# A change to a kernel

A Trainium2 kernel in Tile for eight cores. Each change is traced through the code before it is run; then its result is given, and at the end why.

## The inputs

From the reference program:

~~~python
D_MODEL = 1024
BATCH = 1
SEQ = 512
DEPTH = 2
HEAD_DIM = 64
A_Q_HEADS = 8
A_KV_HEADS = 2
A_GROUP = A_Q_HEADS // A_KV_HEADS
A_WINDOW = 128
A_BLOCK = 128
B_HEADS = 8
GRID_W = 64
NA_KH = 8
NA_KW = 16
RET_HEADS = 8
RET_DK = D_MODEL // RET_HEADS
RET_DV = 2 * D_MODEL // RET_HEADS
RET_CHUNK = 128
D_FF = 4 * D_MODEL
N_EVEN = (DEPTH + 1) // 2
N_ODD = DEPTH // 2
EVEN_SPLITS = (A_Q_HEADS * HEAD_DIM, A_KV_HEADS * HEAD_DIM, A_KV_HEADS * HEAD_DIM,
               B_HEADS * HEAD_DIM, B_HEADS * HEAD_DIM, B_HEADS * HEAD_DIM)
EVEN_IN = sum(EVEN_SPLITS)
EVEN_MIX = (A_Q_HEADS + B_HEADS) * HEAD_DIM
ODD_SPLITS = (RET_HEADS * RET_DK, RET_HEADS * RET_DK, RET_HEADS * RET_DV, RET_HEADS * RET_DV)
ODD_IN = sum(ODD_SPLITS)
ODD_MIX = RET_HEADS * RET_DV
RMS_EPS = 1e-6
GN_EPS = 1e-5
kernel_name = 'hybrid_swa_natten_retention_encoder'
_drawn_inputs = setup_float32
def setup_float32(seed: int = 0) -> dict:
    key = jax.random.key(0)
    ks = jax.random.split(key, 20)
    f32 = jnp.float32
    def nrm(k, shape, scale):
        return jax.random.normal(k, shape, f32) * scale
    def gain(k, shape):
        return 1.0 + 0.02 * jax.random.normal(k, shape, f32)
    hr = jnp.arange(RET_HEADS, dtype=f32)
    gamma = 1.0 - 2.0 ** (-5.0 - hr)
    base_logit = jnp.log(gamma) - jnp.log1p(-gamma)
    return {
        'x': nrm(ks[0], (BATCH, SEQ, D_MODEL), 1.0),
        'attn_norm_e': gain(ks[1], (N_EVEN, D_MODEL)),
        'w_in_e': nrm(ks[2], (N_EVEN, D_MODEL, EVEN_IN), D_MODEL ** -0.5),
        'q_norm_a': gain(ks[3], (N_EVEN, HEAD_DIM)),
        'k_norm_a': gain(ks[4], (N_EVEN, HEAD_DIM)),
        'sink_a': nrm(ks[5], (N_EVEN, A_Q_HEADS), 0.5),
        'q_norm_b': gain(ks[6], (N_EVEN, HEAD_DIM)),
        'k_norm_b': gain(ks[7], (N_EVEN, HEAD_DIM)),
        'rpb_b': nrm(ks[8], (N_EVEN, B_HEADS, 2 * NA_KH - 1, 2 * NA_KW - 1), 0.02),
        'w_out_e': nrm(ks[9], (N_EVEN, EVEN_MIX, D_MODEL), EVEN_MIX ** -0.5),
        'ret_norm_o': gain(ks[10], (N_ODD, D_MODEL)),
        'w_in_o': nrm(ks[11], (N_ODD, D_MODEL, ODD_IN), D_MODEL ** -0.5),
        'decay_fwd_o': base_logit[None] + nrm(ks[12], (N_ODD, RET_HEADS), 0.05),
        'decay_bwd_o': base_logit[None] + nrm(ks[13], (N_ODD, RET_HEADS), 0.05),
        'ret_gn_o': gain(ks[14], (N_ODD, ODD_MIX)),
        'w_out_o': nrm(ks[15], (N_ODD, ODD_MIX, D_MODEL), ODD_MIX ** -0.5),
        'mlp_norm': gain(ks[16], (DEPTH, D_MODEL)),
        'w_mlp_in': nrm(ks[17], (DEPTH, D_MODEL, D_FF), D_MODEL ** -0.5),
        'w_mlp_out': nrm(ks[18], (DEPTH, D_FF, D_MODEL), D_FF ** -0.5),
    }
def setup_float32(seed=0):
    import zlib
    import numpy as np
    out = dict(_drawn_inputs(seed))
    spreads = {}
    factors = {'attn_norm_e': 6.672,
     'q_norm_a': 8.0,
     'k_norm_a': 8.0,
     'sink_a': 8.0,
     'q_norm_b': 8.0,
     'k_norm_b': 8.0,
     'rpb_b': 8.0,
     'ret_norm_o': 3.334,
     'ret_gn_o': 22.415,
     'mlp_norm': 7.427}
    for name, (base, spread) in spreads.items():
        noise = np.random.default_rng([zlib.crc32(name.encode()), seed]).standard_normal(out[name].shape)
        drawn = base * np.exp(spread * noise) if base else spread * noise
        out[name] = __import__('jax').numpy.asarray(drawn.astype(out[name].dtype))
    for name, factor in factors.items():
        out[name] = (out[name] * factor).astype(out[name].dtype)
    return out
def setup_inputs():
    return {k: jnp.asarray(v).astype(jnp.bfloat16) for k, v in setup_float32(0).items()}
~~~

## The kernel

This version passes the check below. Parts that the changes do not touch are left out, as marked.

~~~python
import math
import ml_dtypes
import numpy as np
import concourse.bass as bass
from concourse import mybir
BF = mybir.dt.bfloat16
FH = mybir.dt.float16
F32 = mybir.dt.float32
AF = mybir.ActivationFunctionType
OP = mybir.AluOpType
AX = mybir.AxisListType
GROUP = [list(range(8))]
NEG = -1e30
def input_shard_spec():
    c = ("core_a", "core_b", "hbm")
    return {
        "sink_a": (None, c),
        "rpb_b": (None, c, None, None),
        "decay_fwd_o": (None, c),
        "decay_bwd_o": (None, c),
        "ret_gn_o": (None, c),
        "w_mlp_in": (None, None, c),
        "w_mlp_out": (None, c, None),
        "w_out_o": (None, c, None),
    }
def _tables():
    p = np.arange(128)[:, None]
    rel = np.arange(384)[None, :] - 128 - p
    alibi = np.stack([np.where(np.abs(rel) <= 128, -(2.0 ** -(h + 1)) * np.abs(rel), NEG) for h in range(8)])
    cl = (127 - np.arange(128)) % 16
    masks = []
    for t, w0 in enumerate((0, 8, 24, 32)):
        c = 16 * t + cl
        cs = np.clip(c - 8, 0, 48)
        kc = w0 + np.arange(32)
        ok = (kc[None] >= cs[:, None]) & (kc[None] < cs[:, None] + 16)
        masks.append(np.broadcast_to(np.where(ok, 0.0, NEG)[:, None, :], (128, 8, 32)))
    masks = np.stack(masks, 1).reshape(128, 1024)
    return alibi.astype(ml_dtypes.bfloat16), masks.astype(ml_dtypes.bfloat16)
W0 = (0, 8, 24, 32)
WOFF = (16, 8, 8, 0)
def kernel(tc, ins, outs):
# ... lines 43 to 46 left out
    rp_d = nc.dram_tensor("rp_scratch", [15, 16, 48], BF)
    x = ins["x"][0]
    out = outs[0][0]
    def after(dma, ins):
        info = mybir.DependencyInfo(mybir.DependencyClass.Sync, mybir.DependencyReason.DATA)
        tc.add_manual_dep(dma.ins, ins.ins.name, info, reason="pace the weight loads")
    sb = tc.sbuf_pool(name="sb", bufs=1)
    wk = tc.sbuf_pool(name="wk", bufs=2)
# ... lines 55 to 57 left out
    with sb as sb, wk as wk, pmm as pmm, ptp as ptp, pac as pac:
        T = lambda shape, dt, name: sb.tile(shape, dt, name=name)
        early_ctx = tc.sbuf_pool(name="early", bufs=1)
        early = early_ctx.__enter__()
        TE = lambda shape, dt, name: early.tile(shape, dt, name=name)
        mm = lambda: pmm.tile([128, 512], F32, name="mm")
        acc512 = lambda: pac.tile([128, 512], F32, name="ac")
        acc_tile = lambda: acc512()[:, 0:256].rearrange("p (k t) -> p k t", t=32)
        V, S, P, G = nc.vector, nc.scalar, nc.tensor, nc.gpsimd
        act = S.activation
        xs = TE([128, 4, 1024], BF, "xs")
        def load_x(n, eng):
            eng.dma_start(out=xs[:, n, :], in_=x[n * 128:(n + 1) * 128, :])
# ... lines 71 to 75 left out
        gsB = T([26, 128], BF, "gsB")
# ... lines 77 to 80 left out
        S.dma_start(out=gsA[:], in_=fold("attn_norm_e"))
# ... lines 82 to 84 left out
        ident, flip, blk, o1024, o256, identh = (sq128(FH if nm == "identh" else BF, nm)[:] for nm in ("ident", "flip", "blk", "o1024", "o256", "identh"))
# ... lines 86 to 89 left out
        G.dma_start(out=rps[:, 16:47], in_=ins["rpb_b"][0, 0])
# ... lines 91 to 93 left out
        kA = TE([128, 512], FH, "kA")
# ... lines 95 to 97 left out
        vA = TE([128, 4, 128], BF, "vA")
# ... lines 99 to 101 left out
        wrp = TE([128, 8, 48], BF, "wrp")
        base = rp_d[:, :, :]
        win = TE([128, 8, 384], BF, "win")
        w_in = ins["w_in_e"][0].rearrange("(k p) n -> p k n", p=128)
        kv = (pid >> 2) * 64
        def load_win(c):
            for i, off in list(enumerate((pid * 64, 768 + pid * 64, 512 + kv, 1280 + pid * 64, 640 + kv, 1792 + pid * 64)))[2 * c:2 * c + 2]:
                nc.sync.dma_start(out=win[:, :, i * 64:(i + 1) * 64], in_=w_in[:, :, bass.ds(off, 64)])
        load_win(0)
        rwin = bass.AP(rps[:].tensor, rps[:].offset, [rps[:].ap[0], [1, 16], [1, 48]])
        nc.sync.dma_start(out=rp_d[:, :, :], in_=rwin)
        load_win(1)
        load_win(2)
        ali = TE([128, 384], BF, "ali")
        nc.sync.dma_start(out=ali[:], in_=alibi_d[bass.ds(pid, 1), :, :].rearrange("o p n -> (o p) n"))
        nc.sync.dma_start(out=scal[:, 0:1], in_=ins["sink_a"][0:1, 0:1].partition_broadcast(128))
        msk = TE([128, 4, 8, 32], BF, "msk")
        nc.sync.dma_start(out=msk[:], in_=masks_d[:, :].rearrange("p (t r c) -> p t r c", t=4, r=8))
        src = bass.AP(base.tensor, 0, [[48, 128], [768, 8], [1, 48]])
        wrp_dma = nc.sync.dma_start(out=wrp[:], in_=src)
        xo = TE([64, 1024], BF, "xo")
        nc.sync.dma_start(out=xo[:], in_=x[bass.ds(pid * 64, 64), :])
        for i, nm in ((1, "decay_fwd_o"), (2, "decay_bwd_o")):
            nc.sync.dma_start(out=scal[:, i:i + 1], in_=ins[nm][0:1, 0:1].partition_broadcast(128))
        for r0, nr, nm in ((0, 8, "ret_norm_o"), (8, 16, "mlp_norm"), (24, 2, "ret_gn_o")):
            nc.sync.dma_start(out=gsB[r0:r0 + nr, :], in_=fold(nm))
        wo = T([128, 8, 1024], BF, "wo")
        w_oe = ins["w_out_e"][0].rearrange("(g r p) n -> g p r n", g=2, p=64)
# ... lines 130 to 133 left out
        def load_mlp(l, w12):
            w1v = w12[:, 0:4, :].rearrange("p a (b n) -> p (a b) n", n=512)
            w2v = w12[:, 4:8, :]
            w1[l] = w1v
            w2[l] = w2v
            s1 = ins["w_mlp_in"][l].rearrange("(k p) n -> p k n", p=128)
            s2 = ins["w_mlp_out"][l].rearrange("(k p) n -> p k n", p=128)
            return [
                *(nc.sync.dma_start(out=w1v[:, 4 * i:4 * i + 4], in_=s1[:, 4 * i:4 * i + 4]) for i in range(2)),
                *(nc.sync.dma_start(out=w2v[:, 2 * i:2 * i + 2], in_=s2[:, 2 * i:2 * i + 2]) for i in range(2)),
            ]
        load_w0 = load_mlp(0, sb.tile([128, 8, 1024], BF, name="w12a", tag="w12a"))
        wio_b = T([128, 8, 768], BF, "wio")
        w_io = ins["w_in_o"][0].rearrange("(k p) n -> p k n", p=128)
        woo = T([128, 2, 1024], BF, "woo")
        def load_wio(c0, n, off):
            return nc.sync.dma_start(out=wio_b[:, :, c0:c0 + n], in_=w_io[:, :, bass.ds(off, n)])
        load0 = [
# ... lines 152 to 160 left out
        orcm = T([128, 2, 8, 32], BF, "orcm")
        orc = [orcm[:, h] for h in range(2)]
        xg = [[T([128, 8, 32], FH if a == 1 else BF, f"xg{a}{h}") for h in range(2)] for a in range(2)]
        xga = [[T([128, 8, 8, 32], FH if a == 1 else BF, f"xga{a}{h}") for h in range(2)] for a in range(2)]
# ... lines 165 to 167 left out
        C = Ctx()
        def open_cc(shared):
            C.ctx = tc.collective(replica_groups=GROUP, shared_outs=shared, sems=20)
            C.cc = C.ctx.__enter__()
            C.sems = list(C.cc.sems)
        def close_cc():
            C.ctx.__exit__(None, None, None)
        open_cc([s[:] for s in (*prec, orcm, *xga[0], *xga[1])])
        def a2a(dst, src, pat):
            s = C.sems.pop(0)
            inc = C.cc.remote_dma_broadcast_einops(dst, src, remote_sem=s, rearrange=pat)
            C.cc.wait_inc(s, inc, acquire=[dst])
        def gather(dst, src, pat):
            s = C.sems.pop(0)
            inc = C.cc.remote_dma_broadcast_einops(dst, src, remote_sem=s, repeat=pat)
            C.cc.wait_inc(s, inc, acquire=[dst])
# ... lines 184 to 192 left out
        one = T([128, 128], BF, "one")[:]
# ... lines 194 to 205 left out
        gq = T([128, 1], F32, "gq")[:]
        gcol = T([128, 26], F32, "gcol")
        def gains(stage, n, dst, mul=1.0):
            gps = ptp.tile([128, 64], BF, name="tp")
            P.transpose(gps[:, 0:n], stage[:], ident[0:n, 0:n])
            V.tensor_scalar(dst[:], gps[:, 0:n], mul, None, op0=OP.mult)
# ... lines 212 to 214 left out
        E = T([128, 4], F32, "E")
        dE = TE([128, 4, 128], BF, "dE")
        gA = gcA[:].unsqueeze(2).to_broadcast([128, 8, 128])
        def x_sq(n):
            junk = wk.tile([128, 1024], BF, name="junk", bufs=1)
            act(junk[:], xs[:, n, :], AF.Square, accum_out=ss[:, n:n + 1])
        def x_eps(hh):
            ns = slice(2 * hh, 2 * hh + 2)
            G.tensor_scalar(E[:, ns], ss[:, ns], 1e-6 / 1024 / 256, 1e-12 / 256, op0=OP.mult, op1=OP.add)
            for n in (2 * hh, 2 * hh + 1):
                V.tensor_scalar(dE[:, n, :], ident, E[:, n:n + 1], None, op0=OP.mult)
        def msk_add(ts):
            for t in ts:
                G.tensor_tensor(msk[:, t], wrp[:, :, WOFF[t]:WOFF[t] + 32], msk[:, t], OP.add)
        def e_bcast(ps, n, stop):
            P.matmul(ps, one, dE[:, n, :], start=True, stop=stop, skip_group_check=True)
        qT = TE([128, 512], FH, "qT")
        vT = TE([128, 512], BF, "vT")
        hs = lambda hh: slice(256 * hh, 256 * hh + 256)
        pq = [[None, None], [None, None]]
        for b, hh in ((0, 0), (1, 0), (1, 1), (0, 1)):
            pq[b][hh] = mm()[:, 0:256]
        sqs, rqs = {}, {}
        def MM(b, hh, k0=0, k1=8):
            for k in range(k0, k1):
                P.matmul(pq[b][hh], win[:, k, b * 128:(b + 1) * 128], xT[:, k, hs(hh)], start=k == 0, stop=k == 7, skip_group_check=True)
        def SQ(b, hh):
            sqs[b, hh] = wk.tile([128, 256], BF, name="qsq")
            act(sqs[b, hh][:], pq[b][hh], AF.Square)
        def SS(hh, bs):
            if hh not in rqs:
                rqs[hh] = (wk.tile([128, 2, 256], F32, name="rq"), {})
            ms = ptp.tile([128, len(bs), 256], F32, name="tp")
            for i, b in enumerate(bs):
                for c in range(2):
                    e_bcast(ms[:, i, 128 * c:128 * c + 128], 2 * hh + c, False)
                P.matmul(ms[:, i], blk, sqs[b, hh][:], start=False, stop=True, skip_group_check=True)
            rqs[hh][1][bs] = ms
        def LE(hh, bs):
            rq = rqs[hh][0][:, bs[0]:bs[-1] + 1]
            act(rq, rqs[hh][1][bs][:], AF.Ln)
            act(rq, rq, AF.Exp, scale=-0.5)
        def FQ(hh):
            V.scalar_tensor_tensor(qT[:, hs(hh)], pq[0][hh], gq, rqs[hh][0][:, 0, :], OP.mult, OP.mult)
        def FA(hh):
            V.tensor_tensor(kA[0:64, hs(hh)], pq[1][hh][0:64], rqs[hh][0][0:64, 1, :], OP.mult)
        def FB(hh):
            V.tensor_tensor(kB[64:128, hs(hh)], pq[1][hh][64:128], rqs[hh][0][64:128, 1, :], OP.mult)
        vps = acc512()
        def warm(n, ps=None):
            ps = mm()[:, 0:128] if ps is None else ps[:, 0:128]
            for _ in range(n):
                P.matmul(ps, ident, ident, start=True, stop=True)
        sk, lam, l1 = (T([128, 2], F32, nm) for nm in ("sk", "lam", "l1"))
        nlb = T([128, 1], F32, "nlb")
        def decay1():
            V.tensor_copy(sk[:], scal[:, 1:3])
            V.scalar_tensor_tensor(l1[:], sk[:], -1.0, sk[:], OP.mult, OP.max)
            V.tensor_scalar(lam[:], sk[:], 0.0, None, op0=OP.min)
            act(l1[:], l1[:], AF.Exp, scale=-1.0)
            act(l1[:], l1[:], AF.Ln, bias=1.0)
        def decay2():
            V.tensor_tensor(lam[:], lam[:], l1[:], OP.subtract)
            V.tensor_scalar(nlb[:], lam[:, 1:2], -1.0, None, op0=OP.mult)
        def MV(hh, k0, k1):
            for k in range(k0, k1):
                P.matmul(vps[:, hs(hh)], win[:, k, 256:384], xT[:, k, hs(hh)], start=k == 0, stop=k == 7, skip_group_check=True)
        tps = {}
        def x_t(n):
            tp = tps[n] = ptp.tile([128, 8, 128], BF, name="tp")
            for k in range(8):
                P.transpose(tp[:, k, :], xs[:, n, k * 128:(k + 1) * 128], ident)
        def x_evac(n):
            xc = xT[:, :, n * 128:(n + 1) * 128]
            V.tensor_tensor(xc, tps[n][:], gA, OP.mult)
        rsb = TE([128, 512], F32, "rsb")
        def RSB():
            ps = acc512()
            for n in range(4):
                e_bcast(ps[:, 128 * n:128 * n + 128], n, True)
            return lambda: act(rsb[:], ps[:], AF.Ln, scale=1e6), lambda: act(rsb[:], rsb[:], AF.Exp, scale=-0.5)
# ... lines 296 to 303 left out
        x_t(1)
        warm(2, wps)
        x_evac(1)
        x_t(2)
# ... lines 308 to 310 left out
        MM(0, 0)
        gains(gsQ, 2, gcQ)
        x_eps(0)
        V.tensor_scalar(gq, gcQ[:, 0:1], gcQ[:, 1:2], 0.125, op0=OP.mult, op1=OP.mult)
        x_eps(1)
        SQ(0, 0)
        MM(1, 0)
        SQ(1, 0)
        SS(0, (0, 1))
# ... lines 320 to 332 left out
        FB(1)
        qB = TE([128, 4, 8, 16], FH, "qB")
        kBr = kB[:].rearrange("p (r c) -> p r c", c=64)
        acc = [acc_tile() for _ in range(2)]
        started = [False, False]
        marks = {}
        tiles = []
        for n in range(4):
            lo, hi = max(0, n - 1), min(4, n + 2)
            N = (hi - lo) * 128
            c0 = (lo - (n - 1)) * 128
            tiles.append(dict(A=True, n=n, lo=lo, N=N, q=qT[:, n * 128:(n + 1) * 128], k=kA[:, lo * 128:hi * 128], bias=[(ident, ali[:, c0:c0 + N])]))
        for t in range(4):
            bias = [(flip, msk[:, t].rearrange("p r c -> p (r c)"))]
            tiles.append(dict(A=False, t=t, N=256, q=qB[:, t].rearrange("p r c -> p (r c)"), k=kBr[:, :, W0[t]:W0[t] + 32], bias=bias))
        def scores(d):
            N = d["N"]
            n1 = N + 1 if d["A"] else N
            sc = d["sc"] = mm()[:, 0:n1]
            P.matmul(sc[:, 0:N], d["q"], d["k"], start=True, stop=False, skip_group_check=True)
            for perm, b in d["bias"]:
                P.matmul(sc[:, 0:N], perm, b, start=False, stop=False, skip_group_check=True)
            if d["A"]:
                P.matmul(sc[:, N:n1], ident, scal[:, 0:1], start=False, stop=True, skip_group_check=True)
        def soft(d):
            n1 = d["sc"].shape[-1]
            negm = wk.tile([128, 1], F32, name="negm", bufs=4)
            V.tensor_reduce(negm[:], d["sc"], AX.X, OP.max, negate=True)
            d["p"] = wk.tile([128, 400], FH, name="p", bufs=8)
            d["sm"] = wk.tile([128, 1], F32, name="sm", bufs=8)
            act(d["p"][:, 0:n1], d["sc"], AF.Exp, bias=negm[:], accum_out=d["sm"][:])
        def recip(d):
            d["ri"] = wk.tile([128, 1], F32, name="ri", bufs=4)
            V.reciprocal(d["ri"][:], d["sm"][:])
        def norm_t(d):
            ri = d["ri"]
            dg = wk.tile([128, 128], FH, name="dg", bufs=4)
            V.tensor_scalar(dg[:], identh, ri[:], None, op0=OP.mult)
            J = d["N"] // 128
            late_tile = not d["A"] and d["t"] > 0
            tp = d["tp"] = pmm.tile([128, 3, 128], F32, name="tpl", tag="mm") if late_tile else ptp.tile([128, 3, 128], F32, name="tp")
            for _ in range(d.get("warm", 0)):
                P.matmul(tp[:, 0, :], identh, identh, start=True, stop=True)
            for j in range(J):
                P.matmul(tp[:, j, :], d["p"][:, j * 128:(j + 1) * 128], dg[:], start=True, stop=True)
        def evac(d):
            J = d["N"] // 128
            tp = d["tp"]
            d["pT"] = wk.tile([128, 3, 128], FH, name="pT", bufs=5)
            if not d["A"] and d["t"] == 2:
                V.tensor_copy(d["pT"][:, 0:J, :], tp[:, 0:J, :])
            else:
                act(d["pT"][:, 0:J, :], tp[:, 0:J, :], AF.Copy)
        def pv1(h, lhsT, rhs, outap):
            P.matmul(outap, lhsT, rhs, start=not started[h], stop=False, skip_group_check=True)
            started[h] = True
        def pv(d):
            pT = d["pT"]
            if d["A"]:
                n = d["n"]
                for j in range(d["N"] // 128):
                    for h in range(2):
                        pv1(h, vA[:, d["lo"] + j, :], pT[:, j, :].rearrange("p (r c) -> p r c", c=64)[:, :, h * 32:(h + 1) * 32], acc[h][:, 2 * n:2 * n + 2, :])
            else:
                t = d["t"]
                h = t // 2
                for j in range(2):
                    pv1(h, vB[:, t * 2 + j, :], pT[:, j, :], acc[h][:, :, 16 * (t % 2):16 * (t % 2) + 16])
                if t % 2 == 1:
                    marks["oa", h] = V.tensor_copy(oa[h][:], acc[h][:])
                    a2a(orc[h], oa[h][:], "R p S f -> S p R f")
        vW = TE([128, 4, 8, 32], BF, "vW")
        di = T([128, 25, 32], F32, "di")
        xr0 = T([128, 8, 64], BF, "xr0")
        vt = {}
        def v_evac():
            V.tensor_tensor(vT[:], vps[:], rsb[:], OP.mult)
            vTr = vT[:].rearrange("p (r c) -> p r c", c=64)
            for t in range(4):
                G.tensor_copy(vW[:, t], vTr[:, :, W0[t]:W0[t] + 32])
            for a in range(4):
                G.iota(di[a * 32:(a + 1) * 32], [[32, 25], [1, 32]], base=-(64 * a + 288), channel_multiplier=-1, allow_small_or_imprecise_dtypes=True)
        def vA_t():
            tp = pmm.tile([128, 8, 128], BF, name="vtp", tag="mm")
            for n in range(4):
                P.transpose(tp[:, n, :], vT[:, n * 128:(n + 1) * 128], ident)
            V.tensor_copy(vA[:, :, 0:64], tp[:, 0:4, 0:64])
            vt[0] = tp
        def vB_t():
            tp = vt[1] = pmm.tile([128, 8, 128], BF, name="vtp", tag="mm")
            for t in range(4):
                for hf in range(2):
                    P.transpose(tp[:, t * 2 + hf, :], vW[:, t, 4 * hf:4 * hf + 4, :].rearrange("p r c -> p (r c)"), ident)
        def vB_evac():
            V.tensor_copy(vB[:, :, 64:128], vt[1][:, :, 64:128])
        def residual():
            xrp = ptp.tile([128, 8, 64], BF, name="tp")
            for k in range(8):
                P.transpose(xrp[:, k, :], xo[:, k * 128:(k + 1) * 128], ident[0:64, 0:64])
            return lambda: act(xr0[:], xrp[:], AF.Copy)
        s_, f_, r_, n_, e_, p_ = (lambda i, g=g: g(tiles[i]) for g in (scores, soft, recip, norm_t, evac, pv))
        for i in (2, 3):
            tiles[i]["warm"] = 4
        s_(0)
        MV(0, 0, 4)
        SS(1, (0,))
        LE(1, (0,))
        f_(0)
        s_(1)
        rsb_ln, rsb_exp = RSB()
        f_(1)
        FQ(1)
        G.tensor_copy(qB[:], qT[:].rearrange("p (r t c) -> p t r c", t=4, c=16))
        msk_add((2, 3))
        rsb_ln()
        MV(0, 4, 8)
        s_(2)
        f_(2)
        rsb_exp()
        s_(3)
        r_(0)
        f_(3)
        MV(1, 0, 8)
        s_(4)
        n_(0)
        f_(4)
        r_(1)
        v_evac()
        s_(5)
        s_(6)
        xr_evac = residual()
        n_(1)
        e_(0)
        xr_evac()
        r_(2)
        f_(5)
        s_(7)
        n_(2)
        r_(3)
        f_(6)
        vA_t()
        e_(1)
        r_(4)
        f_(7)
        vB_t()
        p_(0)
        n_(3)
        e_(2)
        r_(5)
        p_(1)
        n_(4)
        e_(3)
        r_(6)
        n_(5)
        p_(2)
        r_(7)
        n_(6)
        n_(7)
        e_(4)
        p_(3)
        vB_evac()
        e_(5)
        e_(6)
        p_(4)
        e_(7)
        p_(5)
        p_(6)
        p_(7)
        decay1()
        gains(gsB, 26, gcol)
        dmat = T([128, 25, 32], BF, "dmat")
        fl = lambda t: t[:].rearrange("p w c -> p (w c)")
        decay2()
        warm(14)
        early_ctx.__exit__(None, None, None)
        late_ctx = tc.sbuf_pool(name="late", bufs=1, reuse_waits="tile")
        late = late_ctx.__enter__()
        w12l = late.tile([128, 8, 1024], BF, name="w12l")
        load1 = load_mlp(1, w12l)
        prec2 = [late.tile([128, 8, 8, 32], BF, name=f"prec2{h}") for h in range(2)]
        xga2 = [late.tile([128, 8, 8, 32], BF, name=f"xga2{h}") for h in range(2)]
        def gb(c0, n=8):
            return gcol[:, c0:c0 + n].unsqueeze(2).to_broadcast([128, n, 32])
        def sqmm(sq):
            ms = ptp.tile([128, 32], F32, name="tp")
            for k in range(8):
                P.matmul(ms[:], o1024, sq[:, k, :], start=k == 0, stop=k == 7)
            ln = wk.tile([128, 32], F32, name="ln")
            act(ln[:], ms[:], AF.Ln, bias=eps6[:])
            return ln
        def rb(r, n=8):
            return r[:].unsqueeze(1).to_broadcast([128, n, 32])
        def r2_of(sq, nm, inv=False):
            ln = sqmm(sq)
            r2 = T([128, 32], F32, nm)
            act(r2[:], ln[:], AF.Exp, scale=-1.0)
            if inv:
                d = T([128, 32], F32, nm + "d")
                act(d[:], ln[:], AF.Exp)
                return r2, d
            return r2
        def square(src):
            sq = wk.tile([128, 8, 32], BF, name="osq")
            act(sq[:], src, AF.Square)
            return sq
        def relu2(ps, hb, f, on_act):
            r = wk.tile([128, 256], F32, name="relu", bufs=4)
            act(r[:], ps, AF.Relu)
            if on_act:
                act(hb[:, f, :], r[:], AF.Square)
            else:
                V.tensor_tensor(hb[:, f, :], r[:], r[:], OP.mult)
        def mlp_in(l, h, X, f, hb, on_act=True, mid=None):
            ps = mm()[:, 0:256]
            for k in range(8):
                marks[l, h, f] = P.matmul(ps, w1[l][:, k, f * 128:(f + 1) * 128], X[:, :, k, :], start=k == 0, stop=k == 7)
            if mid:
                mid()
            relu2(ps, hb, f, on_act)
        def put(h, m, ps, on_act=None):
            dst = part[h][:, :, m, :]
            src = ps.rearrange("p (s t) -> p s t", t=32)
            if m % 2 if on_act is None else on_act:
                act(dst, src, AF.Copy)
            else:
                V.tensor_copy(dst, src)
        def mlp_out(l, h, hb, m):
            def part_f(ps, m, f):
                marks[l, h, 4 + m] = P.matmul(ps, w2[l][:, f, m * 128:(m + 1) * 128], hb[:, f, :], start=f == 0, stop=f == 3, skip_group_check=True)
            if m == 0:
                first = [mm()[:, 0:256] for _ in range(3)]
                for i in range(3):
                    for f in range(3):
                        part_f(first[i], i, f)
                for i in range(3):
                    part_f(first[i], i, 3)
                    put(h, i, first[i])
            elif m > 2:
                ps = mm()[:, 0:256]
                for f in range(4):
                    part_f(ps, m, f)
                put(h, m, ps)
        A2 = "R p S m t -> S p R m t"
        def send(h, m0, m1, pr):
            a2a(pr[h][:, :, m0:m1, :], part[h][:, :, m0:m1, :], A2)
        def part_sum(pr, m0, m1, ps, first=True):
            for r in range(8):
                P.matmul(ps[:, m0:m1, :].rearrange("p k t -> p (k t)"), ident, pr[:, r, m0:m1, :].rearrange("p k t -> p (k t)"), start=first and r == 0, stop=r == 7, skip_group_check=True)
        def part_red(pr, m0, m1, dst):
            V.tensor_reduce(dst, pr[:, :, m0:m1, :].rearrange("p r k t -> p k t r"), AX.X, OP.add)
        x1, r2a, x1sq = [None, None], [None, None], [None, None]
        for h in range(2):
            x1[h] = T([128, 8, 32], F32, f"x1_{h}")
            x1sq[h] = wk.tile([128, 8, 32], BF, name="osq")
        psj = []
        for j in range(2):
            ps = acc512()[:, 0:256].rearrange("p (k t) -> p k t", t=64)
            psj.append(ps)
            js = slice(4 * j, 4 * j + 4)
            P.matmul(ps, ident, xr0[:, js], start=True, stop=False, skip_group_check=True)
            for m in range(4):
                for r in range(8):
                    marks["in0"] = P.matmul(ps[:, m, :], wo[:, r, (4 * j + m) * 128:(4 * j + m + 1) * 128], orcm[:, :, r, :], start=False, stop=r == 7, skip_group_check=True)
            V.tensor_tensor(xg[0][0][:, js], ps[:, :, 0:32], gb(8 + 4 * j, 4), OP.mult)
            gather(xga[0][0][:, :, js], xg[0][0][:, js], "R p k t -> S p R k t")
            V.tensor_tensor(xg[0][1][:, js], ps[:, :, 32:64], gb(8 + 4 * j, 4), OP.mult)
        gather(xga[0][1][:], xg[0][1][:], "R p k t -> S p R k t")
        warm(13)
        for h in range(2):
            for j in range(2):
                js = slice(4 * j, 4 * j + 4)
                src = psj[j][:, :, 32 * h:32 * h + 32]
                act(x1sq[h][:, js], src, AF.Square)
                act(x1[h][:, js], src, AF.Copy)
        x2 = [None, None]
        x2sq = [None, None]
        x2s = [None, None]
        def odd_x2(h, j, on_pe):
            if j == 0:
                x2[h] = T([128, 8, 32], F32, f"x2_{h}")
                x2sq[h] = wk.tile([128, 8, 32], BF, name="osq")
                x2t[h] = wk.tile([128, 8, 32], F32, name="t1")
            js = slice(4 * j, 4 * j + 4)
            src = t1 = x2t[h][:, js]
            if on_pe:
                ps = acc_tile()
# ... lines 619 to 625 left out
        def x2_gain(h):
            x2g[h] = wk.tile([128, 8, 32], F32, name="t2")
            V.tensor_tensor(x2g[h][:], x2[h][:], gb(0), OP.mult)
        def x2_sq(h, j):
            js = slice(4 * j, 4 * j + 4)
            act(x2sq[h][:, js], x2[h][:, js], AF.Square)
        x2t = {}
        def odd_send(h, ln=None):
            ln = ln or sqmm(x2sq[h])
            r1 = wk.tile([128, 32], F32, name="r1")
# ... lines 636 to 650 left out
        def odd_copy(h):
            Xc[h] = wk.tile([128, 8, 8, 32], FH, name="Xc", bufs=1)
            for j in range(2):
                rs_ = slice(4 * j, 4 * j + 4)
                V.tensor_copy(Xc[h][:, :, rs_], xga[1][h][:, rs_].rearrange("p r k t -> p k r t"))
        def odd_qk(h, bs=(0, 1)):
            X = xga[1][h]
# ... lines 658 to 669 left out
        def odd_v(h, js=(0, 1), mid=None):
            for j in js:
                ps = mm()[:, 0:256]
                for k in range(8):
                    P.matmul(ps, Xc[h][:, k, 4 * j:4 * j + 4, :].rearrange("p r t -> p (r t)"), wio_b[:, k, 256:512], start=k == 0, stop=k == 7)
                    if mid and k == 3:
                        mid()
                vj = wk.tile([128, 256], BF, name="vj")
                nm = wk.tile([128, 1], F32, name="nm")
                act(vj[:], ps, AF.Copy, scale=-1.0 / 256, accum_out=nm[:])
                V.tensor_scalar(vo[:, 2 * h + j, :], ps, nm[:], None, op0=OP.add)
        gps, sig = {}, {}
        def odd_g(h, bs):
            X = xga[1][h]
            if h not in gps:
                gps[h] = acc512()[:].rearrange("p (b t) -> p b t", b=2)
            for b in bs:
                for k in range(8):
                    P.matmul(gps[h][:, b, :], wio_b[:, k, 512 + b * 128:640 + b * 128], X[:, :, k, :], start=k == 0, stop=k == 7, skip_group_check=True)
        def silu(h, steps=range(4), bs=slice(0, 2)):
            if h not in sig:
                sig[h] = wk.tile([128, 2, 256], F32, name="sige")
# ... lines 692 to 701 left out
        def silu_gate(h, bs=(0, 1)):
            e = sig[h]
            for b in bs:
                V.scalar_tensor_tensor(sg[:, b, h, :], gps[h][:, b, :], gcol[:, 24 + b:25 + b], e[:, b, :], OP.mult, OP.mult)
        hbs = {}
        def hb_tile(l, h):
            hbs[l, h] = wk.tile([128, 4, 256], BF, name="hb")
            return hbs[l, h]
        hb = hb_tile(0, 0)
        pss = [mm()[:, 0:256] for _ in range(4)]
        for j in range(2):
            for f in range(4):
                for k in range(4 * j, 4 * j + 4):
                    marks[0, 0, f] = P.matmul(pss[f], w1[0][:, k, f * 128:(f + 1) * 128], xga[0][0][:, :, k, :], start=k == 0, stop=k == 7, skip_group_check=True)
                if j == 1:
                    relu2(pss[f], hb, f, f % 2 == 1)
            if j == 0:
                e1 = xga2[0][:].rearrange("p r k t -> p (r k t)").bitcast(F32)[:, 0:800]
                V.tensor_scalar(e1, fl(di), nlb[:], None, op0=OP.mult)
        r2a[0] = r2_of(x1sq[0], "r2_00")
        r2a[1] = r2_of(x1sq[1], "r2_01")
        for m in range(8):
            mlp_out(0, 0, hb, m)
            if m == 0:
                V.scalar_tensor_tensor(fl(di), fl(di), lam[:, 0:1], e1, OP.mult, OP.min)
            if m == 3:
                act(fl(dmat), fl(di), AF.Exp, bias=lnk[:])
            if m % 4 == 3:
                send(0, m - 3, m + 1, prec)
        hb = hb_tile(0, 1)
        for f in range(4):
            mlp_in(0, 1, xga[0][1], f, hb)
            if f == 0:
                odd_x2(0, 0, False)
                odd_x2(0, 1, False)
                x2_gain(0)
            if f == 2:
# ... lines 739 to 747 left out
        aTs = [wk.tile([128, 4, 256], BF, name="aT") for _ in range(2)]
        def ret_scores(h, kts):
            ps = mm()[:].rearrange("p (a t) -> p a t", a=2)
            for a, kt in enumerate(kts):
                P.matmul(ps[:, a], ko[:, kt, :], qo[:, h, :], start=True, stop=True, skip_group_check=True)
            return lambda: ret_decay(h, kts, ps)
        def ret_decay(h, kts, ps):
            for a, kt in enumerate(kts):
                w0 = h - kt // 2 - 8 * (kt % 2) + 9
                V.tensor_tensor(aTs[h][:, kt, :].rearrange("p (r c) -> p r c", c=32), ps[:, a].rearrange("p (r c) -> p r c", c=32), dmat[:, w0:w0 + 15:2, :], OP.mult)
# ... lines 758 to 776 left out
        fr = sb.tile([64, 8, 1024], BF, name="fr", tag="w12a")
# ... lines 778 to 780 left out
        def ret_pv(h):
            ps = mm()[:].rearrange("p (b t) -> p b t", b=2)
            for b in range(2):
                for kt in range(4):
                    P.matmul(ps[:, b, :], vo[:, kt, b * 128:(b + 1) * 128], aTs[h][:, kt, :], start=kt == 0, stop=kt == 3, skip_group_check=True)
            ysq[h] = wk.tile([128, 2, 256], BF, name="ysq")
            act(ysq[h][:], ps, AF.Square)
            yps[h] = ps
            if h == 0:
                ret_gate(h)
        def ret_gate(h):
            ysg[h] = wk.tile([128, 2, 256], BF, name="ysg")
            V.tensor_tensor(ysg[h][:], yps[h], sg[:, :, h, :], OP.mult)
        rts = {}
        def ret_norm(h):
            ms = ptp.tile([128, 256], F32, name="tp")
            for b in range(2):
                P.matmul(ms[:], o256, ysq[h][:, b, :], start=b == 0, stop=b == 1)
            rt = rts[h] = wk.tile([128, 256], F32, name="rt")
            act(rt[:], ms[:], AF.Ln, bias=eps5[:])
            act(rt[:], rt[:], AF.Exp, scale=-0.5)
        XP = (((0, 4), (4, 8)), ((0, 4), (4, 8)))
        def odd_out(h, ms, also=None):
            for m in ms:
                ps = mm()[:, 0:256]
                for b in range(2):
                    P.matmul(ps, woo[:, b, m * 128:(m + 1) * 128], ysg[h][:, b, :], start=b == 0, stop=b == 1)
                V.tensor_tensor(part[h][:, :, m, :], ps.rearrange("p (s t) -> p s t", t=32), rts[h][:].rearrange("p (s t) -> p s t", t=32), OP.mult)
                if also:
                    also(m)
                if m % 4 == 3:
                    send(h, m - 3, m + 1, prec2)
        x3, r2b, x3sq = [None, None], [None, None], [None, None]
        x3ps = {}
        def odd_x3(h, j):
            m0, m1 = XP[h][j]
            js = slice(m0, m1)
            ps = acc_tile() if j == 0 or h else (ptp.tile([128, 512], F32, name="tp") if j == 1 else mm())[:, 0:256].rearrange("p (k t) -> p k t", t=32)
            x3ps.setdefault(h, {})[j] = ps
            for i, part2 in enumerate(x2s[h]):
                P.matmul(ps[:, js].rearrange("p k t -> p (k t)"), ident, part2[:, js].rearrange("p k t -> p (k t)"), start=i == 0, stop=False, skip_group_check=True)
            part_sum(prec2[h], m0, m1, ps, False)
            V.tensor_tensor(xg[0][h][:, js], ps[:, js], gb(16 + m0, m1 - m0), OP.mult)
            gather(xga2[h][:, :, js], xg[0][h][:, js], "R p k t -> S p R k t")
        def odd_x3v(h, j):
            if j == 0:
                x3[h] = T([128, 8, 32], F32, f"x3_{h}")
            js = slice(4 * j, 4 * j + 4)
            t1 = wk.tile([128, 4, 32], F32, name="t1f")
            part_red(prec2[h], 4 * j, 4 * j + 4, t1[:])
            V.tensor_tensor(x3[h][:, js], t1[:], x2[h][:, js], OP.add)
            V.tensor_tensor(xg[0][h][:, js], x3[h][:, js], gb(16 + 4 * j, 4), OP.mult)
            gather(xga2[h][:, :, js], xg[0][h][:, js], "R p k t -> S p R k t")
        def x3_save(h):
            pss = x3ps.get(h, {})
            if x3[h] is None:
                x3[h] = T([128, 8, 32], F32, f"x3_{h}")
            x3sq[h] = wk.tile([128, 8, 32], BF, name="osq")
            for j, (m0, m1) in enumerate(XP[h]):
                js = slice(m0, m1)
                if j in pss:
                    V.tensor_copy(x3[h][:, js], pss[j][:, js])
                act(x3sq[h][:, js], pss[j][:, js] if j in pss else x3[h][:, js], AF.Square)
        def also(m):
            if m % 2 == 0:
                silu(1, (m // 2,))
# ... lines 847 to 863 left out
        xdf = late.tile([128, 8, 32], F32, name="xdf")
        def x3d(d):
            G.tensor_tensor(xdf[:], x3[1][:], rb(d), OP.mult)
            G.tensor_copy(xd[0][:], xdf[:])
            G.tensor_tensor(xd[1][:], xdf[:], xd[0][:], OP.subtract)
        def finish_v(m0, m1, on_pe):
            n = m1 - m0
            t1 = wk.tile([128, 4, 32], F32, name="t1f")
# ... lines 872 to 879 left out
            xb = wk.tile([128, 4, 32], BF, name="xb")
            V.tensor_tensor(xb[:], t1[:], x3[0][:, m0:m1], OP.add)
            return xb
        def finish_p(m0, m1):
            n = m1 - m0
            ps = acc_tile() if m0 < 6 else mm()[:, 0:256].rearrange("p (k t) -> p k t", t=32)
            for i in range(2):
                P.matmul(ps[:, m0:m1, :].rearrange("p k t -> p (k t)"), ident, xd[i][:, m0:m1].rearrange("p k t -> p (k t)"), start=i == 0, stop=False, skip_group_check=True)
            part_sum(prec[1], m0, m1, ps, False)
            xb = wk.tile([128, 4, 32], BF, name="xb")
            V.tensor_tensor(xb[:, 0:n], ps[:, m0:m1], rb(r2b[1], n), OP.mult)
            return xb
        def finish_t(h, m0, m1, xb):
            ho = slice(32 * h, 32 * h + 32)
            n = m1 - m0
            cs = slice(128 * m0, 128 * m1)
            tp = ptp.tile([32, 4, 128], BF, name="tp")
            for k in range(n):
                P.transpose(tp[:, k, :], xb[:, k, :], ident)
            V.tensor_copy(fo[ho, cs], tp[:, 0:n].rearrange("p k f -> p (k f)"))
            gather(fr[ho, :, cs], fo[ho, cs], "R p f -> S p R f")
            nc.sync.dma_start(out=out.rearrange("(r h p) d -> h p r d", h=2, p=32)[h][:, :, cs], in_=fr[ho, :, cs])
# ... lines 902 to 940 left out
        order_ctx.__exit__(None, None, None)
        late_ctx.__exit__(None, None, None)
        after(load_w0[2], marks["oa", 1])
        after(load_w0[3], marks["in0"])
        for dma, at in zip((*load0, *load1), ((0, 0, 0), (0, 0, 0), (0, 0, 1), (0, 0, 2), (0, 0, 11), (0, 1, 0), (0, 1, 1), (0, 1, 11), (0, 1, 11))):
            after(dma, marks[at])
~~~

## The check

Each version is built for the chip and then run in the instruction-level simulator with its race detector on. The run must end, and the outputs must be finite and agree with the reference within bounds. A version can fail by a data race, a semaphore race, a deadlock, NaN or inf, wrong values, a read of memory that it has not written, or a refusal by the build. The simulator fills memory that was never written with NaN and refuses most reads of bytes that still belong to an earlier tile. Tile gives a tile its slot at its first write; tiles of one tag take their slots in the order in which the code first writes them, while other ready work may be reordered; a deadlock over slots is found when the kernel is built.

## Change 1, to the kernel above

~~~diff
--- before.py
+++ after.py
@@ -25,7 +25,7 @@
     }
 def _tables():
     p = np.arange(128)[:, None]
-    rel = np.arange(384)[None, :] - 128 - p
+    rel = np.arange(544)[None, :] - 160 - 64 * (p // 32) - p % 32
     alibi = np.stack([np.where(np.abs(rel) <= 128, -(2.0 ** -(h + 1)) * np.abs(rel), NEG) for h in range(8)])
     cl = (127 - np.arange(128)) % 16
     masks = []
@@ -112,7 +112,7 @@
         nc.sync.dma_start(out=rp_d[:, :, :], in_=rwin)
         load_win(1)
         load_win(2)
-        ali = TE([128, 384], BF, "ali")
+        ali = TE([128, 544], BF, "ali")
         nc.sync.dma_start(out=ali[:], in_=alibi_d[bass.ds(pid, 1), :, :].rearrange("o p n -> (o p) n"))
         nc.sync.dma_start(out=scal[:, 0:1], in_=ins["sink_a"][0:1, 0:1].partition_broadcast(128))
         msk = TE([128, 4, 8, 32], BF, "msk")
@@ -255,7 +255,8 @@
             act(rq, rqs[hh][1][bs][:], AF.Ln)
             act(rq, rq, AF.Exp, scale=-0.5)
         def FQ(hh):
-            V.scalar_tensor_tensor(qT[:, hs(hh)], pq[0][hh], gq, rqs[hh][0][:, 0, :], OP.mult, OP.mult)
+            half = lambda ap: ap.rearrange("p (r h c) -> p r h c", h=2, c=32)
+            V.scalar_tensor_tensor(qT[:, hs(hh)].rearrange("p (h r c) -> p r h c", h=2, c=32), half(pq[0][hh]), gq, half(rqs[hh][0][:, 0, :]), OP.mult, OP.mult)
         def FA(hh):
             V.tensor_tensor(kA[0:64, hs(hh)], pq[1][hh][0:64], rqs[hh][0][0:64, 1, :], OP.mult)
         def FB(hh):
@@ -313,6 +314,9 @@
         x_eps(0)
         V.tensor_scalar(gq, gcQ[:, 0:1], gcQ[:, 1:2], 0.125, op0=OP.mult, op1=OP.mult)
         x_eps(1)
+        di = T([128, 25, 32], F32, "di")
+        for a in range(4):
+            G.iota(di[a * 32:(a + 1) * 32], [[32, 25], [1, 32]], base=-(64 * a + 288), channel_multiplier=-1, allow_small_or_imprecise_dtypes=True)
         SQ(0, 0)
         MM(1, 0)
         SQ(1, 0)
@@ -337,11 +341,11 @@
         started = [False, False]
         marks = {}
         tiles = []
-        for n in range(4):
-            lo, hi = max(0, n - 1), min(4, n + 2)
-            N = (hi - lo) * 128
-            c0 = (lo - (n - 1)) * 128
-            tiles.append(dict(A=True, n=n, lo=lo, N=N, q=qT[:, n * 128:(n + 1) * 128], k=kA[:, lo * 128:hi * 128], bias=[(ident, ali[:, c0:c0 + N])]))
+        for g in range(2):
+            for h in range(2):
+                c0 = 160 - 128 * g - 32 * h
+                q0 = 256 * g + 128 * h
+                tiles.append(dict(A=True, g=g, h=h, N=384, q=qT[:, q0:q0 + 128], k=kA[:, 128 * g:128 * g + 384], bias=[(ident, ali[:, c0:c0 + 384])]))
         for t in range(4):
             bias = [(flip, msk[:, t].rearrange("p r c -> p (r c)"))]
             tiles.append(dict(A=False, t=t, N=256, q=qB[:, t].rearrange("p r c -> p (r c)"), k=kBr[:, :, W0[t]:W0[t] + 32], bias=bias))
@@ -378,7 +382,7 @@
         def evac(d):
             J = d["N"] // 128
             tp = d["tp"]
-            d["pT"] = wk.tile([128, 3, 128], FH, name="pT", bufs=5)
+            d["pT"] = wk.tile([128, 3, 128], FH, name="pT", bufs=7)
             if not d["A"] and d["t"] == 2:
                 V.tensor_copy(d["pT"][:, 0:J, :], tp[:, 0:J, :])
             else:
@@ -389,10 +393,9 @@
         def pv(d):
             pT = d["pT"]
             if d["A"]:
-                n = d["n"]
-                for j in range(d["N"] // 128):
-                    for h in range(2):
-                        pv1(h, vA[:, d["lo"] + j, :], pT[:, j, :].rearrange("p (r c) -> p r c", c=64)[:, :, h * 32:(h + 1) * 32], acc[h][:, 2 * n:2 * n + 2, :])
+                g, h = d["g"], d["h"]
+                for j in range(3):
+                    pv1(h, vA[:, g + j, :], pT[:, j, :].rearrange("p (r c) -> p r c", c=32), acc[h][:, 4 * g:4 * g + 4, :])
             else:
                 t = d["t"]
                 h = t // 2
@@ -402,7 +405,6 @@
                     marks["oa", h] = V.tensor_copy(oa[h][:], acc[h][:])
                     a2a(orc[h], oa[h][:], "R p S f -> S p R f")
         vW = TE([128, 4, 8, 32], BF, "vW")
-        di = T([128, 25, 32], F32, "di")
         xr0 = T([128, 8, 64], BF, "xr0")
         vt = {}
         def v_evac():
@@ -410,8 +412,6 @@
             vTr = vT[:].rearrange("p (r c) -> p r c", c=64)
             for t in range(4):
                 G.tensor_copy(vW[:, t], vTr[:, :, W0[t]:W0[t] + 32])
-            for a in range(4):
-                G.iota(di[a * 32:(a + 1) * 32], [[32, 25], [1, 32]], base=-(64 * a + 288), channel_multiplier=-1, allow_small_or_imprecise_dtypes=True)
         def vA_t():
             tp = pmm.tile([128, 8, 128], BF, name="vtp", tag="mm")
             for n in range(4):
@@ -431,79 +431,109 @@
                 P.transpose(xrp[:, k, :], xo[:, k * 128:(k + 1) * 128], ident[0:64, 0:64])
             return lambda: act(xr0[:], xrp[:], AF.Copy)
         s_, f_, r_, n_, e_, p_ = (lambda i, g=g: g(tiles[i]) for g in (scores, soft, recip, norm_t, evac, pv))
+        def gb(c0, n=8):
+            return gcol[:, c0:c0 + n].unsqueeze(2).to_broadcast([128, n, 32])
+        x1, r2a, x1sq = [None, None], [None, None], [None, None]
+        for h in range(2):
+            x1[h] = T([128, 8, 32], F32, f"x1_{h}")
+            x1sq[h] = wk.tile([128, 8, 32], BF, name="osq")
+        psj = [[None, None], [None, None]]
+        def out_proj(h):
+            for j in range(2):
+                bank = acc512() if h else mm()
+                ps = psj[h][j] = bank[:, 0:128].rearrange("p (k t) -> p k t", t=32)
+                js = slice(4 * j, 4 * j + 4)
+                P.matmul(ps, ident, xr0[:, js, 32 * h:32 * h + 32], start=True, stop=False, skip_group_check=True)
+                for m in range(4):
+                    for r in range(8):
+                        marks["op", h] = P.matmul(ps[:, m, :], wo[:, r, (4 * j + m) * 128:(4 * j + m + 1) * 128], orcm[:, h, r, :], start=False, stop=r == 7, skip_group_check=True)
+                V.tensor_tensor(xg[0][h][:, js], ps, gb(8 + 4 * j, 4), OP.mult)
+                if h == 0:
+                    gather(xga[0][h][:, :, js], xg[0][h][:, js], "R p k t -> S p R k t")
+            if h:
+                gather(xga[0][h][:], xg[0][h][:], "R p k t -> S p R k t")
+        def x1_save(h):
+            for j in range(2):
+                js = slice(4 * j, 4 * j + 4)
+                act(x1sq[h][:, js], psj[h][j], AF.Square)
+                act(x1[h][:, js], psj[h][j], AF.Copy)
+        tiles = [tiles[i] for i in (0, 1, 2, 4, 5, 3, 6, 7)]
         for i in (2, 3):
             tiles[i]["warm"] = 4
-        s_(0)
         MV(0, 0, 4)
         SS(1, (0,))
         LE(1, (0,))
+        s_(0)
         f_(0)
         s_(1)
         rsb_ln, rsb_exp = RSB()
         f_(1)
         FQ(1)
-        G.tensor_copy(qB[:], qT[:].rearrange("p (r t c) -> p t r c", t=4, c=16))
+        for t in range(4):
+            G.tensor_copy(qB[:, t].rearrange("p (g r) c -> p g r c", g=2), qT[:].rearrange("p (g h r t c) -> p h t g r c", h=2, r=4, t=2, c=16)[:, t // 2, t % 2])
+        rsb_ln()
         msk_add((2, 3))
-        rsb_ln()
         MV(0, 4, 8)
         s_(2)
         f_(2)
         rsb_exp()
+        MV(1, 0, 8)
         s_(3)
         r_(0)
         f_(3)
-        MV(1, 0, 8)
         s_(4)
         n_(0)
         f_(4)
-        r_(1)
+        r_(2)
         v_evac()
         s_(5)
+        xr_evac = residual()
         s_(6)
-        xr_evac = residual()
-        n_(1)
+        n_(2)
         e_(0)
         xr_evac()
-        r_(2)
+        r_(3)
         f_(5)
-        s_(7)
-        n_(2)
-        r_(3)
-        f_(6)
         vA_t()
-        e_(1)
-        r_(4)
-        f_(7)
-        vB_t()
-        p_(0)
         n_(3)
         e_(2)
-        r_(5)
-        p_(1)
+        vB_t()
+        r_(4)
+        f_(6)
+        p_(0)
         n_(4)
         e_(3)
+        r_(1)
+        s_(7)
+        vB_evac()
+        p_(2)
+        e_(4)
+        n_(1)
+        p_(3)
+        f_(7)
+        p_(4)
+        gains(gsB, 26, gcol)
+        r_(5)
+        e_(1)
+        n_(5)
+        p_(1)
         r_(6)
-        n_(5)
-        p_(2)
+        n_(6)
+        e_(5)
         r_(7)
-        n_(6)
         n_(7)
-        e_(4)
-        p_(3)
-        vB_evac()
-        e_(5)
         e_(6)
-        p_(4)
+        out_proj(0)
+        p_(5)
         e_(7)
-        p_(5)
         p_(6)
         p_(7)
         decay1()
-        gains(gsB, 26, gcol)
         dmat = T([128, 25, 32], BF, "dmat")
         fl = lambda t: t[:].rearrange("p w c -> p (w c)")
         decay2()
-        warm(14)
+        warm(8)
+        x1_save(0)
         early_ctx.__exit__(None, None, None)
         late_ctx = tc.sbuf_pool(name="late", bufs=1, reuse_waits="tile")
         late = late_ctx.__enter__()
@@ -511,8 +541,6 @@
         load1 = load_mlp(1, w12l)
         prec2 = [late.tile([128, 8, 8, 32], BF, name=f"prec2{h}") for h in range(2)]
         xga2 = [late.tile([128, 8, 8, 32], BF, name=f"xga2{h}") for h in range(2)]
-        def gb(c0, n=8):
-            return gcol[:, c0:c0 + n].unsqueeze(2).to_broadcast([128, n, 32])
         def sqmm(sq):
             ms = ptp.tile([128, 32], F32, name="tp")
             for k in range(8):
@@ -580,30 +608,6 @@
                 P.matmul(ps[:, m0:m1, :].rearrange("p k t -> p (k t)"), ident, pr[:, r, m0:m1, :].rearrange("p k t -> p (k t)"), start=first and r == 0, stop=r == 7, skip_group_check=True)
         def part_red(pr, m0, m1, dst):
             V.tensor_reduce(dst, pr[:, :, m0:m1, :].rearrange("p r k t -> p k t r"), AX.X, OP.add)
-        x1, r2a, x1sq = [None, None], [None, None], [None, None]
-        for h in range(2):
-            x1[h] = T([128, 8, 32], F32, f"x1_{h}")
-            x1sq[h] = wk.tile([128, 8, 32], BF, name="osq")
-        psj = []
-        for j in range(2):
-            ps = acc512()[:, 0:256].rearrange("p (k t) -> p k t", t=64)
-            psj.append(ps)
-            js = slice(4 * j, 4 * j + 4)
-            P.matmul(ps, ident, xr0[:, js], start=True, stop=False, skip_group_check=True)
-            for m in range(4):
-                for r in range(8):
-                    marks["in0"] = P.matmul(ps[:, m, :], wo[:, r, (4 * j + m) * 128:(4 * j + m + 1) * 128], orcm[:, :, r, :], start=False, stop=r == 7, skip_group_check=True)
-            V.tensor_tensor(xg[0][0][:, js], ps[:, :, 0:32], gb(8 + 4 * j, 4), OP.mult)
-            gather(xga[0][0][:, :, js], xg[0][0][:, js], "R p k t -> S p R k t")
-            V.tensor_tensor(xg[0][1][:, js], ps[:, :, 32:64], gb(8 + 4 * j, 4), OP.mult)
-        gather(xga[0][1][:], xg[0][1][:], "R p k t -> S p R k t")
-        warm(13)
-        for h in range(2):
-            for j in range(2):
-                js = slice(4 * j, 4 * j + 4)
-                src = psj[j][:, :, 32 * h:32 * h + 32]
-                act(x1sq[h][:, js], src, AF.Square)
-                act(x1[h][:, js], src, AF.Copy)
         x2 = [None, None]
         x2sq = [None, None]
         x2s = [None, None]
@@ -715,17 +719,20 @@
                     marks[0, 0, f] = P.matmul(pss[f], w1[0][:, k, f * 128:(f + 1) * 128], xga[0][0][:, :, k, :], start=k == 0, stop=k == 7, skip_group_check=True)
                 if j == 1:
                     relu2(pss[f], hb, f, f % 2 == 1)
+                if (j, f) == (1, 0):
+                    out_proj(1)
             if j == 0:
                 e1 = xga2[0][:].rearrange("p r k t -> p (r k t)").bitcast(F32)[:, 0:800]
                 V.tensor_scalar(e1, fl(di), nlb[:], None, op0=OP.mult)
+        x1_save(1)
         r2a[0] = r2_of(x1sq[0], "r2_00")
-        r2a[1] = r2_of(x1sq[1], "r2_01")
         for m in range(8):
             mlp_out(0, 0, hb, m)
             if m == 0:
                 V.scalar_tensor_tensor(fl(di), fl(di), lam[:, 0:1], e1, OP.mult, OP.min)
             if m == 3:
                 act(fl(dmat), fl(di), AF.Exp, bias=lnk[:])
+                r2a[1] = r2_of(x1sq[1], "r2_01")
             if m % 4 == 3:
                 send(0, m - 3, m + 1, prec)
         hb = hb_tile(0, 1)
@@ -941,6 +948,6 @@
         order_ctx.__exit__(None, None, None)
         late_ctx.__exit__(None, None, None)
         after(load_w0[2], marks["oa", 1])
-        after(load_w0[3], marks["in0"])
+        after(load_w0[3], marks["op", 0])
         for dma, at in zip((*load0, *load1), ((0, 0, 0), (0, 0, 0), (0, 0, 1), (0, 0, 2), (0, 0, 11), (0, 1, 0), (0, 1, 1), (0, 1, 11), (0, 1, 11))):
             after(dma, marks[at])
~~~

### Trace

1. Hunks in order.
   - `_tables`: `rel` goes from 384 to 544 columns, with a new row formula.
   - `ali` becomes [128,544].
   - `FQ` writes `qT` in (half, row, column) order.
   - `di` and its four iotas move ahead of `SQ(0, 0)`.
   - The four A tiles become (g,h), each with N=384.
   - `pT` bufs go 5→7.
   - `pv` feeds one `acc[h]` per A tile.
   - `qB` is built by four copies.
   - The tile order is permuted and the schedule rewritten.
   - `out_proj`/`x1_save` replace the joint `psj` block, using tags `mm` and `ac`.
   - `gb` moves up, and `gains(gsB)` moves earlier.
   - `r2a[1]` moves to m==3.
   - The pace mark changes from `in0` to `("op", 0)`.

2. Query layout. The source `p (r h c)` is 64r+32h+c. The destination `p (h r c) -> p r h c` is 128h+32r+c. Both are [128,4,2,32]. Output steps are 32,128,1, three free dims; the Trainium skill (VectorE scalar operands page) names a layout with three 3-D patterns, and the operands here are three free dims or fewer. There is one PSUM input, `pq[0][hh]`, and the other tensor is in SBUF. `gq` is written before this point. Tile (g,h) reads `qT` from 256g+128h: starts 0,128,256,384. The first two lie in `hs(0)`, the last two in `hs(1)`.

3. Is the bias aligned? Partition p=32r+c of tile (g,h) is token 256g+64r+32h+c, and key j is 128g+j, so the distance is j-128g-32h-64r-c. The table gives (c0+j)-160-64r-c with c0=160-128g-32h, which is the same. For (0,0), c0=160 and the slice ends at 544, the full width. For (1,1), c0=0. Keys 0..383 cover queries 0..255 within 128, and keys 128..511 cover queries 256..511. Excess keys get -1e30. The `alibi_d` declaration is left out; the load takes every column of it.

4. Does tile 0 read unwritten `kA`? It now needs columns 0:384, so `FA(1)` must come first. `FA(1)` falls in left-out lines. In the passing text the old tile 1 also read `kA[:, 0:384]`, and nothing printed between `FB(1)` and its `s_(1)` calls `FA`. Those hunks leave the left-out lines alone, so the write precedes.

5. `qB`. 512 = 2·2·4·2·16. For t=0 the slice is h=0,t'=0; for t=3 it is h=1,t'=1, columns 48..63 of each row. Destination row 4g+r matches token 256g+64r. The copies run on GpSimd, SBUF to SBUF, and are traced after `FQ(1)` and before `s_(3)`, the first B tile.

6. Score sizes: n1=385 in a 512-fp32 bank, and `p` has 400 columns. `tp` [128,3,128] F32 is 1536 bytes, one bank.

7. PV. The new order is 0:A00, 1:A01, 2:A10, 3:B0, 4:B1, 5:A11, 6:B2, 7:B3. Calls run p0,p2,p3,p4,p1,p5,p6,p7. `acc[0]` gets A00 (rows 0:4, first `start=True`), A10 (rows 4:8), B0, B1, and then `t % 2 == 1` evacuates it with nothing missing. `acc[1]` gets A01, A11, B2, B3, then evacuates. The PSUM skill page says a start clears the bits of its whole bank, and later non-start writes overwrite clear columns and add to set ones; each `acc` has its own bank and starts once. Chunk `g + j` reaches 3 at most, within `vA`'s 4. `vA_t` precedes `p_(0)`, and `vB_evac` precedes `p_(3)`.

8. Rings.
   - `ri` (4): order 0,2,3,4,1,5,6,7. The fifth, `r_(1)`, takes the slot freed by `n_(0)`; the eighth needs `n_(4)`, traced long before.
   - `pT` (7): the eighth, `e_(7)`, needs `p_(0)`, which is done.
   - `dg` (4): each is consumed inside its own `norm_t`.
   - `osq`: `x1sq[0]` and `x1sq[1]` take two. The next printed allocation is in `odd_x2`, after `r2a[1]` at m==3.

9. PSUM tag `mm`. The pool size is left out, but `pss` holds four together. Could the moved work exceed four? Around `s_(7)`: `vt[1]`, tpl4 and sc7 make three. At `out_proj(0)`: tpl6 has been freed by `e_(6)`, tpl7 is live, plus two banks: three. `warm(8)` takes a fourth. `e_(7)` frees tpl7 without needing any later slot. `x1_save(0)` frees both banks before the four `pss`.

10. Tag `ac`. From `vps` on, first-write order is `vps`, RSB, `acc[0]`, `acc[1]`, then `out_proj(1)`'s two. Under a two-slot reading, `acc[0]` waits for `rsb_ln` and `acc[1]` for `v_evac`; the last two wait for the `oa` copies. No holder needs a tile that waits for its bank. Tag `tp`: `n_(0)`, `xrp`, then `n_(2)` waits for `e_(0)`, which reads only tile 0. `gains` sits beside tp1, and `e_(1)` precedes `n_(5)`.

11. `out_proj`. Each bank holds [4,32]. The residual matmul starts the bank once; the 32 matmuls use `start=False` over disjoint columns m, so nothing is cleared midway. `xr0[:, js, 32h:32h+32]` and `orcm[:, h, r, :]` are the halves that the old 64-wide form joined. `gcol` is written by `gains(gsB...)` before `out_proj(0)`. `xr_evac()` precedes it too, and `orc[0]` is acquired in `p_(4)`.

12. Can cores wait in a circle? `out_proj(0)` needs only `orc[0]`, sent after `p_(4)`. Its two gathers need no `orc[1]`. Then `p_(7)` sends `orc[1]`, and `out_proj(1)` reads it after `relu2(pss[0])`. All cores follow this order. Semaphore pops remain two a2a and three gathers in this part, within `sems=20`.

13. `MV(1, 0, 8)` still follows `MV(0, 4, 8)`, so its start clears bits only after half 0 is complete. `v_evac` follows both.

14. Pacing. `load_w0[3]` waits for the last `out_proj(0)` matmul. That matmul needs `wo`, loaded ahead of `load_mlp(0)`, and nothing from `w2[0]`. `load_w0[2]` waits for `oa,1`, whose chain contains no w12a reader. `load0[0]` waits on `marks[0, 0, 0]`, which precedes `out_proj(1)`; that function uses `wo`, a different tile.

15. `di`, `x1` and `xr0` are in the `sb` pool, so closing `early` after `x1_save(0)` takes nothing they use. `e1` in `xga2[0]` is consumed at m==0, as ordered before. `tiles` is rebound before the lambdas run, and they read the rebound name. `x1_save(1)` precedes both `r2a[1]` and `odd_x2`.

16. Space grows by 320 bytes for `ali` and 1536 for two `pT` slots. The total cannot be formed from the printed tiles, so it is a residual risk only. `odd_x2` and `silu` are partly left out; `x1` and `r2a` are still filled before the first `odd_x2` call.

17. Weighing: no step leads to a fault. The riskiest new access is the first PE read of `orcm[:, 0]` while the `h=1` exchange is still outstanding. It is closed by `a2a(orc[h], ...)` with `acquire=[dst]` on that half, after `acc[0]` got all four contributions. The forecast is that the version passes, with SBUF space and unseen lines as the remaining doubt.

Verdict before the run: it passes the check (chance of passing: 85 in 100).

### Result

The version was refused by the build.

~~~text
AssertionError: scalar_tensor_tensor: out lowers to [[512, 128], [32, 4], [128, 2], [1, 32]], which has 3 free dimensions of more than one element; the compiler back end takes at most two besides the partition dimension (contiguous dimensions merge: slice or rearrange the operand so that they do, or issue one scalar_tensor_tensor per outer index) (the compiler back end: "ScalarTensorTensor instruction requires 2D or 3D inputs")
~~~

## Trying a fix

The message concerns the output of `scalar_tensor_tensor` in `FQ`, at most two free dimensions being accepted. The new rearrange of `qT[:, hs(hh)]` walks row r by 32, half h by 128 and column c by 1, hence `[[512, 128], [32, 4], [128, 2], [1, 32]]`. Row then half has steps 32 and 128 with counts 4 and 2, so nothing merges. Step 2 counted three free dimensions and wrongly accepted them. The inputs, steps 64, 32 and 1, do merge into one run of 256. A repair can keep the half-major layout with fewer dimensions. One instruction per half leaves a contiguous output of 128 elements and inputs of steps 64 and 1. The other printed `scalar_tensor_tensor` calls have at most two. The `qB` copies are `tensor_copy`, which already took three free dimensions in the passing kernel.

~~~diff
--- before.py
+++ after.py
@@ -257,5 +257,7 @@
         def FQ(hh):
             half = lambda ap: ap.rearrange("p (r h c) -> p r h c", h=2, c=32)
-            V.scalar_tensor_tensor(qT[:, hs(hh)].rearrange("p (h r c) -> p r h c", h=2, c=32), half(pq[0][hh]), gq, half(rqs[hh][0][:, 0, :]), OP.mult, OP.mult)
+            for h in range(2):
+                q0 = 256 * hh + 128 * h
+                V.scalar_tensor_tensor(qT[:, q0:q0 + 128].rearrange("p (r c) -> p r c", c=32), half(pq[0][hh])[:, :, h], gq, half(rqs[hh][0][:, 0, :])[:, :, h], OP.mult, OP.mult)
         def FA(hh):
             V.tensor_tensor(kA[0:64, hs(hh)], pq[1][hh][0:64], rqs[hh][0][0:64, 1, :], OP.mult)
~~~

Each call now has shapes [128, 4, 32], a contiguous output and inputs with two free dimensions, so the refusal should go. The two calls fill disjoint ranges of 128 columns, together the same 256 as before, with the same values. No tile or slot is added. What remains is a second fault hidden by the early refusal: the 1856 bytes that `ali` and `pT` add per partition, the left-out lines, or the new slot and exchange order. The slot orders recount cleanly. Chance of passing: 73 in 100.

The patched version passed the check.

The pass confirms that one call per half meets the limit, and that the rest of change 1 passes with it, SBUF space and the left-out `FA(1)` included; the patched version was not run on a chip. The patch cures the fault for the check: half-major `qT` stays, and each `FQ` issues two instructions instead of one. No other printed `scalar_tensor_tensor` needs mending.

## Why change 1 failed

The rule that decides the case comes from the build's message: `scalar_tensor_tensor` takes at most two free dimensions of more than one element, counted after contiguous neighbours merge. Neighbours merge only where the outer step equals the inner step times the inner count. Before the change, the call wrote `qT[:, hs(hh)]` as one contiguous run of 256, so nothing in it came near the limit.

On a chip. The build refuses this version, so no program exists and nothing reaches a chip.

The trace in hindsight. Step 2 went wrong. It wrote down the steps 32, 128 and 1 and then accepted three free dimensions because a skill page names a layout with three 3-D patterns. That remark describes the layout `s3s3d3_tt`, and the step took it for the limit of `scalar_tensor_tensor`. A test of whether neighbours merge would have shown that none do in the output. The limit itself came from the message.

Step 4 argued from left-out lines. The patched version keeps tile 0 reading `kA` up to column 384 and passes, so its conclusion stands. The doubt over SBUF space in step 16 is settled too, since the patched version keeps the added bytes.

To carry over. When a rearrange is put on an operand of `scalar_tensor_tensor`, write its step and count list, merge contiguous neighbours, and check that at most two free dimensions of more than one element remain; do not borrow the limit of another instruction's layout.
